# A change to a kernel

A Trainium2 kernel in Tile. Each change is traced through the code before it is run; then its result is given, and at the end why.

## The inputs

From the reference program:

~~~python
D_MODEL = 1024
BATCH = 1
SEQ = 512
DEPTH = 2
N_MIXERS = 2
EXPAND = 2
D_INNER = EXPAND * D_MODEL
M_HEADS = 4
M_HEAD_DIM = D_INNER // M_HEADS
CONV_WIDTH = 4
G_HEADS = 4
G_KEY_DIM = D_INNER // 2
G_KEY_HEAD = G_KEY_DIM // G_HEADS
G_VAL_HEAD = D_INNER // G_HEADS
G_GATE_RANK = 16
G_GATE_TAU = 16.0
G_IN_WIDTH = 2 * G_KEY_DIM + 2 * D_INNER + G_GATE_RANK
CHUNK = 64
NORM_EPS = 1e-6
N_MLSTM_LAYERS = (DEPTH + 1) // 2
N_GLA_LAYERS = DEPTH // 2
kernel_name = 'hybrid_mlstm_gla_sandwich'
_drawn_inputs = setup_inputs
def setup_inputs(seed: int = 0) -> dict:
    key = jax.random.key(seed)
    ks = jax.random.split(key, 24)
    nA, nB, E, D = N_MLSTM_LAYERS, N_GLA_LAYERS, D_INNER, D_MODEL
    def nrm(k, shape, scale=1.0):
        return jax.random.normal(k, shape, jnp.float32) * scale
    f_bias = jnp.linspace(3.0, 6.0, M_HEADS, dtype=jnp.float32)[None, :] + nrm(ks[10], (nA, M_HEADS), 0.1)
    i_bias = nrm(ks[11], (nA, M_HEADS), 0.1)
    return {
        'x': nrm(ks[0], (BATCH, SEQ, D)),
        'pre_norm_w': 1.0 + nrm(ks[1], (DEPTH, D), 0.02),
        'post_norm_w': 1.0 + nrm(ks[2], (DEPTH, D), 0.02),
        'm_w_in': nrm(ks[3], (nA, D, 2 * E), D ** -0.5),
        'm_conv_w': nrm(ks[4], (nA, CONV_WIDTH, E), CONV_WIDTH ** -0.5),
        'm_conv_b': nrm(ks[5], (nA, E), 0.02),
        'm_wq': nrm(ks[6], (nA, M_HEADS, M_HEAD_DIM, M_HEAD_DIM), M_HEAD_DIM ** -0.5),
        'm_wk': nrm(ks[7], (nA, M_HEADS, M_HEAD_DIM, M_HEAD_DIM), M_HEAD_DIM ** -0.5),
        'm_wv': nrm(ks[8], (nA, M_HEADS, M_HEAD_DIM, M_HEAD_DIM), M_HEAD_DIM ** -0.5),
        'm_w_gate': nrm(ks[9], (nA, 3 * E, 2 * M_HEADS), 0.1 * (3 * E) ** -0.5),
        'm_b_gate': jnp.concatenate([i_bias, f_bias], axis=-1),
        'm_norm_w': 1.0 + nrm(ks[12], (nA, E), 0.02),
        'm_skip': 1.0 + nrm(ks[13], (nA, E), 0.02),
        'm_w_out': nrm(ks[14], (nA, E, D), E ** -0.5),
        'g_w_in': nrm(ks[15], (nB, D, G_IN_WIDTH), D ** -0.5),
        'g_w_gate_up': nrm(ks[16], (nB, G_GATE_RANK, G_KEY_DIM), G_GATE_RANK ** -0.5),
        'g_b_gate': nrm(ks[17], (nB, G_KEY_DIM), 0.1),
        'g_norm_w': 1.0 + nrm(ks[18], (nB, E), 0.02),
        'g_w_out': nrm(ks[19], (nB, E, D), E ** -0.5),
    }
def setup_inputs(seed=0):
    import zlib
    import numpy as np
    out = dict(_drawn_inputs(seed))
    spreads = {}
    factors = {}
    for name, (base, spread) in spreads.items():
        noise = np.random.default_rng([zlib.crc32(name.encode()), seed]).standard_normal(out[name].shape)
        drawn = base * np.exp(spread * noise) if base else spread * noise
        out[name] = __import__('jax').numpy.asarray(drawn.astype(out[name].dtype))
    for name, factor in factors.items():
        out[name] = (out[name] * factor).astype(out[name].dtype)
    return out
~~~

## The kernel

This version passes the check below.

~~~python
from contextlib import ExitStack
import numpy as np
import concourse.bass as bass
import concourse.tile as tile
from concourse import mybir
from concourse._compat import with_exitstack
F32 = mybir.dt.float32
F32R = mybir.dt.float32r
I32 = mybir.dt.int32
AF = mybir.ActivationFunctionType
ALU = mybir.AluOpType
AX = mybir.AxisListType
P = 128
T = 512
D = 1024
E = 2048
KD = D // P
KE = E // P
NH = 4
HT = 4
EPS = 1e-6
NEG = -1.0e30
OFF = [0, 512, 896, 1152]
WID = [512, 384, 256, 128]
SW = 1280
PV_PRE = 0
PV_POST = 16
PV_CW = 32
PV_CB = 96
PV_MNW = 112
PV_SKIP = 128
PV_GB = 144
PV_GNW = 152
PV_BI = 168
PV_BF = 169
NPV = 170
@with_exitstack
def tile_mlstm_gla(ctx, tc, xT, pvec, cst, wg, wvT, w_min, w_qk, w_v, w_mout,
                   w_gqk, w_gr, w_gu, w_gv, w_gz, w_gout, outT):
    nc = tc.nc
    PS = bass.MemoryType.PSUM
    cp = ctx.enter_context(tc.tile_pool(name="cp", bufs=1))
    wp = ctx.enter_context(tc.tile_pool(name="wp", bufs=3))
    bp = ctx.enter_context(tc.tile_pool(name="bp", bufs=1))
    tp = ctx.enter_context(tc.tile_pool(name="tp", bufs=1))
    dp = ctx.enter_context(tc.tile_pool(name="dp", bufs=1, space=bass.MemoryType.DRAM))
    pp = ctx.enter_context(tc.tile_pool(name="pp", bufs=1, space=PS))
    NBLK = 16
    def blk(name, dt=F32):
        return bp.tile([P, 4, T], dt, tag="blk", bufs=NBLK, name=name)
    def psum(name):
        return pp.tile([P, T], F32, tag="ps", bufs=7, name=name)
    def tmp(name, dt=F32):
        return tp.tile([P, T], dt, tag="tmp", bufs=5, name=name)
    def mm(out, lhsT, rhs, start, stop):
        nc.tensor.matmul(out, lhsT=lhsT, rhs=rhs, start=start, stop=stop)
    pv = cp.tile([P, NPV], F32, name="pv")
    nc.scalar.dma_start(pv, pvec)
    def col(i, n=1, rows=P):
        return pv[0:rows, i:i + n]
    xs = [blk(f"xs{i}") for i in range(2)]
    xTv = xT.rearrange("(b k p) t -> b p k t", p=P, k=4)
    for i in range(2):
        for j in range(2):
            nc.sync.dma_start(xs[i][:, 2 * j:2 * j + 2, :], xTv[i, :, 2 * j:2 * j + 2, :])
    def load_chunk(src):
        raw = wp.tile([P, 1024], F32, tag="raw", name="raw")
        nc.sync.dma_start(raw, src)
        return raw
    def wchunk(src):
        raw = load_chunk(src)
        hi = wp.tile([P, 1024], F32R, tag="whi", bufs=2, name="whi")
        lo = wp.tile([P, 1024], F32R, tag="wlo", bufs=2, name="wlo")
        nc.scalar.copy(hi, raw)
        nc.vector.tensor_sub(lo, raw, hi.bitcast(F32))
        return hi, lo
    cs = cp.tile([P, 4 * P + 20], F32, name="cs")
    nc.scalar.dma_start(cs, cst)
    ident = cs[:, 0:P]
    ones_f = cs[:, P:2 * P]
    selg = cs[:, 3 * P:4 * P]
    csr = cp.tile([P, 3 * P + 20], F32R, name="csr")
    nc.vector.tensor_copy(csr[:, 0:3 * P], cs[:, 0:3 * P])
    nc.vector.tensor_copy(csr[:, 3 * P:], cs[:, 4 * P:])
    ident_r = csr[:, 0:P]
    ones_r = csr[:, P:2 * P]
    mneg_r = csr[:, 2 * P:3 * P]
    sel_r = csr[:, 3 * P:3 * P + 20]
    epst = cp.tile([P, 1], F32, name="epst")
    nc.vector.memset(epst, EPS)
    def split(hi, lo, src):
        nc.scalar.copy(hi, src)
        nc.vector.tensor_sub(lo, src, hi.bitcast(F32))
    def rstd_from(sumsq_ps, n, out):
        sd = tmp("sd")
        nc.scalar.activation(sd, sumsq_ps, AF.Sqrt, bias=epst, scale=1.0 / n)
        nc.vector.reciprocal(out, sd)
    def sumsq_all(tiles):
        acc = None
        for t in tiles:
            sq = tmp("sq")
            nc.scalar.square(sq, t)
            if acc is None:
                acc = sq
            else:
                nc.vector.tensor_add(acc, acc, sq)
        ps = psum("ssq")
        mm(ps, ones_f, acc, True, True)
        return ps
    def prenorm(srcs, layer):
        ps = sumsq_all(srcs)
        rs = tmp("rs")
        rstd_from(ps, D, rs)
        his = [blk(f"hhi{i}", F32R) for i in range(2)]
        los = [blk(f"hlo{i}", F32R) for i in range(2)]
        for k in range(KD):
            hf = tmp("hf")
            nc.vector.scalar_tensor_tensor(hf, srcs[k], col(PV_PRE + 8 * layer + k), rs,
                                           op0=ALU.mult, op1=ALU.mult)
            split(his[k // 4][:, k % 4, :], los[k // 4][:, k % 4, :], hf)
        hi = [his[k // 4][:, k % 4, :] for k in range(KD)]
        lo = [los[k // 4][:, k % 4, :] for k in range(KD)]
        return hi, lo
    def proj(ps, chunks, rhi, rlo, n=P):
        per = 1024 // n
        tot = len(chunks) * per
        i = 0
        for whi, wlo in chunks:
            for kk in range(per):
                sl = slice(kk * n, (kk + 1) * n)
                mm(ps, whi[:, sl], rhi[i], i == 0, False)
                mm(ps, whi[:, sl], rlo[i], False, False)
                mm(ps, wlo[:, sl], rhi[i], False, i == tot - 1)
                i += 1
    def natural(pss, chunk, base, lhi, llo, total):
        whi, wlo = chunk
        for kk in range(2):
            k = base + kk
            sl = slice(kk * T, (kk + 1) * T)
            for st in range(4):
                tb = slice(st * P, (st + 1) * P)
                mm(pss[st], lhi[k][:, tb], whi[:, sl], k == 0, False)
                mm(pss[st], lhi[k][:, tb], wlo[:, sl], False, False)
                mm(pss[st], llo[k][:, tb], whi[:, sl], False, k == total - 1)
    wgs = cp.tile([P, 48, 8], F32, name="wgs")
    nc.scalar.dma_start(wgs, wg)
    wgr = cp.tile([P, 32, 16], F32R, name="wgr")
    nc.scalar.copy(wgr[:, :, 0:8], wgs[:, 0:32, :])
    nc.vector.tensor_sub(wgr[:, :, 8:16], wgs[:, 0:32, :], wgr[:, :, 0:8].bitcast(F32))
    hhi, hlo = prenorm([xs[k // 4][:, k % 4, :] for k in range(KD)], 0)
    wur = cp.tile([P, 16, 16], F32R, name="wur")
    def gate_fold():
        ps = psum("gf").rearrange("p (a b) -> p a b", b=8)
        for h in range(NH):
            wt = blk("wvt")
            nc.sync.dma_start(wt, wvT[h])
            for kt in range(4):
                for et in range(4):
                    mm(ps[:, 4 * h + kt, :], wt[:, et, kt * P:(kt + 1) * P],
                       wgs[:, 32 + 4 * h + et, :], et == 0, et == 3)
        nc.scalar.copy(wur[:, :, 0:8], ps[:, 0:16, :])
        nc.vector.tensor_sub(wur[:, :, 8:16], ps[:, 0:16, :], wur[:, :, 0:8].bitcast(F32))
    uc_d = dp.tile([NH, P, 4, T], F32, name="uc_d")
    gacc = pp.tile([P, T], F32, tag="gacc", name="gacc")
    gcount = [0]
    def gate_add(w, hi, lo):
        for r in (hi, lo):
            mm(gacc[0:16, :], w, r, gcount[0] == 0, gcount[0] == 95)
            gcount[0] += 1
    A = [tp.tile([P, SW], F32, tag="A", bufs=4, name=f"A{h}") for h in range(NH)]
    V = [None] * NH
    def u_stage(h):
        uhi, ulo = blk(f"uhi{h}", F32R), blk(f"ulo{h}", F32R)
        chi, clo = blk(f"chi{h}", F32R), blk(f"clo{h}", F32R)
        for i in range(4):
            n = 4 * h + i
            ps = psum("u")
            proj(ps, [wchunk(w_min[n])], hhi, hlo)
            split(uhi[:, i, :], ulo[:, i, :], ps)
            c = tmp("conv")
            nc.scalar.activation(c, ps, AF.Identity, bias=col(PV_CB + n), scale=col(PV_CW + 48 + n))
            for j in range(1, 4):
                nc.vector.scalar_tensor_tensor(c[:, j:], ps[:, 0:T - j], col(PV_CW + 16 * (3 - j) + n),
                                               c[:, j:], op0=ALU.mult, op1=ALU.add)
            uc = tmp("uc")
            nc.scalar.activation(uc, c, AF.Silu)
            nc.scalar.dma_start(uc_d[h, :, i, :], uc)
            split(chi[:, i, :], clo[:, i, :], uc)
        l4 = lambda t: [t[:, i, :] for i in range(4)]
        return l4(uhi), l4(ulo), l4(chi), l4(clo)
    def v_stage(h, uhi, ulo):
        pss = [psum(f"v{st}") for st in range(4)]
        for c in range(2):
            natural(pss, wchunk(w_v[2 * h + c]), 2 * c, uhi, ulo, 4)
        for i in range(4):
            gate_add(wur[:, 4 * h + i, :], uhi[i], ulo[i])
        V[h] = blk(f"V{h}")
        for st in range(4):
            vs = tp.tile([P, 1], F32, tag="vs", bufs=4, name="vs")
            vr = tmp("vr")
            nc.scalar.activation(vr, pss[st], AF.Copy, accum_out=vs)
            vm = tp.tile([P, 1], F32, tag="vm", bufs=4, name="vm")
            nc.vector.tensor_scalar_mul(vm, vs, -1.0 / T)
            nc.vector.tensor_scalar_add(V[h][:, st, :], vr, vm)
    def qk_stage(h, chi, clo):
        res = []
        for which in range(2):
            ohi, olo = blk(f"o{which}hi{h}", F32R), blk(f"o{which}lo{h}", F32R)
            for c in range(2):
                whi, wlo = wchunk(w_qk[which, 2 * h + c])
                for e in range(2):
                    i = 2 * c + e
                    ps = psum("qk")
                    for k in range(4):
                        sl = slice(k * 256 + e * P, k * 256 + (e + 1) * P)
                        mm(ps, whi[:, sl], chi[k], k == 0, False)
                        mm(ps, whi[:, sl], clo[k], False, False)
                        mm(ps, wlo[:, sl], chi[k], False, k == 3)
                    split(ohi[:, i, :], olo[:, i, :], ps)
            for i in range(4):
                gate_add(wgr[:, 16 * which + 4 * h + i, :], ohi[:, i, :], olo[:, i, :])
            res += [ohi, olo]
        return res
    def score_stage(h, qhi, qlo, khi, klo):
        for sb in range(4):
            ps = psum("sc")
            ts = slice(sb * P, T)
            sl = slice(sb * P, (sb + 1) * P)
            o = ps[:, 0:WID[sb]]
            for k in range(4):
                mm(o, khi[:, k, sl], qhi[:, k, ts], k == 0, False)
                mm(o, khi[:, k, sl], qlo[:, k, ts], False, False)
                mm(o, klo[:, k, sl], qhi[:, k, ts], False, k == 3)
            nc.scalar.mul(A[h][:, OFF[sb]:OFF[sb] + WID[sb]], o, float(T) ** -0.5)
    prev = None
    for h in range(NH):
        uhi, ulo, chi, clo = u_stage(h)
        if h == 0:
            gate_fold()
        v_stage(h, uhi, ulo)
        if prev is not None:
            score_stage(h - 1, *prev)
        prev = qk_stage(h, chi, clo)
    score_stage(NH - 1, *prev)
    R16 = 16
    rbuf = [blk(f"rbuf{i}") for i in range(3)]
    rcount = [0]
    def rows(name):
        i = rcount[0]
        rcount[0] += 1
        return rbuf[i // 4][0:R16, i % 4, :]
    gs = rows("gs")
    nc.scalar.copy(gs, gacc[0:16, :])
    ips = psum("ips")
    fps = psum("fps")
    mm(ips[0:R16, :], selg[0:16, 0:16], gs, True, True)
    mm(fps[0:R16, :], selg[0:16, 16:32], gs, True, True)
    gi = rows("gi")
    nc.scalar.activation(gi, ips[0:R16, :], AF.Identity, bias=col(PV_BI, rows=R16))
    ab = rows("ab")
    nc.scalar.activation(ab, fps[0:R16, :], AF.Abs, bias=col(PV_BF, rows=R16))
    nc.scalar.activation(ab, ab, AF.Exp, scale=-1.0)
    nc.scalar.activation(ab, ab, AF.Ln, bias=1.0)
    lf = rows("lf")
    nc.vector.tensor_scalar(lf, fps[0:R16, :], scalar1=col(PV_BF, rows=R16), scalar2=0.0,
                            op0=ALU.add, op1=ALU.min)
    nc.vector.tensor_sub(lf, lf, ab)
    br = tp.tile([P, T], F32R, tag="br", name="br")
    nc.vector.memset(br.bitcast(F32), 0.0)
    mrow = rows("mrow")
    nc.vector.tensor_tensor_scan(mrow, lf, gi, 0.0, op0=ALU.add, op1=ALU.max)
    fm = rows("fm")
    nc.vector.tensor_tensor(fm.rearrange("p (b t) -> p b t", t=P), lf.rearrange("p (b t) -> p b t", t=P),
                            selg[0:R16, 32:36].unsqueeze(2).broadcast_to([R16, 4, P]), op=ALU.mult)
    zr = rows("zr")
    nc.vector.memset(zr, 0.0)
    gl = rows("gl")
    nc.vector.tensor_tensor_scan(gl, fm, zr, 0.0, op0=ALU.add, op1=ALU.add)
    ar = rows("ar")
    nc.vector.tensor_sub(ar, gi, gl)
    bb = rows("bb")
    nc.vector.tensor_sub(bb, gl, mrow)
    nc.scalar.copy(br[0:16, :], bb)
    nc.vector.tensor_sub(br[32:48, :], bb, br[0:16, :].bitcast(F32))
    nc.scalar.copy(br[64:80, :], mrow)
    nc.vector.tensor_sub(br[96:112, :], mrow, br[64:80, :].bitcast(F32))
    aps = psum("aps")
    for sb in range(4):
        nc.tensor.transpose(aps[:, sb * R16:(sb + 1) * R16], ar[:, sb * P:(sb + 1) * P], ident[0:R16, 0:R16])
    ac = cp.tile([P, 4 * R16], F32, name="ac")
    nc.vector.tensor_copy(ac, aps[:, 0:4 * R16])
    zs = [None] * NH
    yhi = [None] * NH
    ylo = [None] * NH
    def z_stage(h, srcs, rhi, rlo):
        zt = blk(f"z{h}")
        for i in range(4):
            ps = psum("z")
            proj(ps, [wchunk(srcs[i])], rhi, rlo)
            nc.scalar.activation(zt[:, i, :], ps, AF.Silu)
        return zt
    def split_scores(h):
        shi = blk("shi", F32R).rearrange("p a b -> p (a b)")[:, 0:SW]
        slo = blk("slo", F32R).rearrange("p a b -> p (a b)")[:, 0:SW]
        split(shi, slo, A[h])
        return shi, slo
    def prep(h):
        w = blk("w").rearrange("p a b -> p (a b)")[:, 0:SW]
        for sb in range(4):
            ps = psum("dm")
            j = 4 * h + sb
            mm(ps[:, 0:WID[sb]], sel_r[0:112, j:j + 1].broadcast_to([112, P]), br[0:112, sb * P:T], True, False)
            mm(ps[:, 0:P], ident_r, mneg_r, False, True)
            nc.scalar.activation(w[:, OFF[sb]:OFF[sb] + WID[sb]], ps[:, 0:WID[sb]], AF.Exp,
                                 bias=ac[:, sb * R16 + j:sb * R16 + j + 1])
        nc.vector.tensor_mul(A[h], A[h], w)
        shi, slo = split_scores(h)
        mps = psum("mps")
        mm(mps, sel_r[0:112, 16 + h:17 + h].broadcast_to([112, P]), br[0:112, :], True, True)
        em = tmp("em")
        nc.scalar.activation(em, mps, AF.Exp, scale=-1.0)
        den = psum("den")
        for sb in range(4):
            sl = slice(OFF[sb], OFF[sb] + WID[sb])
            mm(den[:, sb * P:T], ones_r, shi[:, sl], sb == 0, False)
            mm(den[:, sb * P:T], ones_r, slo[:, sl], False, sb == 3)
        ad = tmp("ad")
        nc.scalar.activation(ad, den, AF.Abs)
        nc.vector.tensor_max(em, em, ad)
        rd = tmp("rd")
        nc.vector.reciprocal(rd, em)
        vhi, vlo = blk("vhi", F32R), blk("vlo", F32R)
        split(vhi, vlo, V[h])
        return shi, slo, vhi, vlo, rd
    def attend(ps, shi, slo, vhi, vlo, vt):
        vs = slice(vt * P, (vt + 1) * P)
        for sb in range(4):
            sl = slice(OFF[sb], OFF[sb] + WID[sb])
            o = ps[:, sb * P:T]
            mm(o, vhi[:, sb, vs], shi[:, sl], sb == 0, False)
            mm(o, vhi[:, sb, vs], slo[:, sl], False, False)
            mm(o, vlo[:, sb, vs], shi[:, sl], False, sb == 3)
    def m_head(h, shi, slo, vhi, vlo, rd):
        hc = blk(f"hc{h}")
        uc = blk(f"ucr{h}")
        nc.sync.dma_start(uc, uc_d[h])
        for vt in range(4):
            ps = psum("num")
            attend(ps, shi, slo, vhi, vlo, vt)
            nc.vector.tensor_mul(hc[:, vt, :], ps, rd)
        ps = sumsq_all([hc[:, vt, :] for vt in range(4)])
        rs = tmp("rsm")
        rstd_from(ps, T, rs)
        yhi[h], ylo[h] = blk(f"yhi{h}", F32R), blk(f"ylo{h}", F32R)
        for vt in range(4):
            n = 4 * h + vt
            y = hc[:, vt, :]
            nc.vector.scalar_tensor_tensor(y, y, col(PV_MNW + n), rs, op0=ALU.mult, op1=ALU.mult)
            nc.vector.scalar_tensor_tensor(y, uc[:, vt, :], col(PV_SKIP + n), y, op0=ALU.mult, op1=ALU.add)
            nc.vector.tensor_mul(y, y, zs[h][:, vt, :])
            split(yhi[h][:, vt, :], ylo[h][:, vt, :], y)
    zsrc = lambda h: [w_min[16 + 4 * h + i] for i in range(4)]
    zs[0] = z_stage(0, zsrc(0), hhi, hlo)
    pr = prep(0)
    for h in range(NH):
        if h + 1 < NH:
            zs[h + 1] = z_stage(h + 1, zsrc(h + 1), hhi, hlo)
        m_head(h, *pr)
        if h + 1 < NH:
            pr = prep(h + 1)
    def out_proj(src):
        os_ = [blk(f"os{i}") for i in range(2)]
        rh = [yhi[k // 4][:, k % 4, :] for k in range(KE)]
        rl = [ylo[k // 4][:, k % 4, :] for k in range(KE)]
        for n in range(KD):
            ps = psum("op")
            proj(ps, [wchunk(src[2 * n]), wchunk(src[2 * n + 1])], rh, rl)
            nc.scalar.copy(os_[n // 4][:, n % 4, :], ps)
        return os_
    def post(os_, xr, layer):
        ot = [os_[k // 4][:, k % 4, :] for k in range(KD)]
        xt = [xr[k // 4][:, k % 4, :] for k in range(KD)]
        ps = sumsq_all(ot)
        rs = tmp("rsp")
        rstd_from(ps, D, rs)
        for k in range(KD):
            nc.vector.scalar_tensor_tensor(ot[k], ot[k], col(PV_POST + 8 * layer + k), rs,
                                           op0=ALU.mult, op1=ALU.mult)
            nc.vector.tensor_add(xt[k], xt[k], ot[k])
        return xt
    xr = [blk(f"xr{i}") for i in range(2)]
    for i in range(2):
        nc.sync.dma_start(xr[i], xTv[i])
    os_ = out_proj(w_mout)
    x1 = post(os_, xr, 0)
    x1_d = dp.tile([2, P, 4, T], F32, name="x1_d")
    for i in range(2):
        nc.scalar.dma_start(x1_d[i], xr[i])
    hhi, hlo = prenorm(x1, 1)
    wgrr = cp.tile([P, 8, 16], F32, name="wgrr")
    nc.scalar.dma_start(wgrr, w_gr)
    wrst = cp.tile([P, 8, 3, 2, 16], F32R, name="wrst")
    for g in range(3):
        nc.scalar.copy(wrst[:, :, g, 0, :], wgrr)
        nc.vector.tensor_sub(wrst[:, :, g, 1, :], wgrr, wrst[:, :, g, 0, :].bitcast(F32))
    gur = blk("gur").rearrange("p a b -> p (a b)")[0:96, 0:1024]
    for g in range(6):
        nc.scalar.dma_start(gur[16 * g:16 * (g + 1), :], w_gu)
    guw = blk("guw", F32R).rearrange("p a b -> p (a b)")[0:96, 0:1024]
    nc.scalar.copy(guw, gur)
    nc.vector.tensor_sub(guw[64:96, :], gur[64:96, :], guw[64:96, :].bitcast(F32))
    rps = psum("rps")
    for k in range(KD):
        lw = wrst[:, k].rearrange("p a b c -> p (a b c)")
        mm(rps[0:96, :], lw, hhi[k], k == 0, False)
        mm(rps[0:96, :], lw, hlo[k], False, k == KD - 1)
    rst = tp.tile([96, T], F32R, tag="br", name="rst")
    nc.scalar.copy(rst, rps[0:96, :])
    nc.vector.tensor_sub(rst[32:64, :], rps[32:64, :], rst[32:64, :].bitcast(F32))
    G = [blk(f"G{i}") for i in range(2)]
    nref = cp.tile([P, 8], F32, name="nref")
    pref = cp.tile([P, 8], F32, name="pref")
    for j in range(8):
        ps = psum("gu")
        mm(ps, guw[:, j * P:(j + 1) * P], rst, True, True)
        ax = tmp("ax")
        nc.scalar.activation(ax, ps, AF.Abs, bias=col(PV_GB + j))
        mn = tmp("mn")
        nc.vector.tensor_scalar(mn, ps, scalar1=col(PV_GB + j), scalar2=0.0, op0=ALU.add, op1=ALU.min)
        nc.scalar.activation(ax, ax, AF.Exp, scale=-1.0)
        nc.scalar.activation(ax, ax, AF.Ln, bias=1.0)
        g = G[j // 4][:, j % 4, :]
        nc.vector.tensor_tensor_scan(g, mn, ax, 0.0, op0=ALU.add, op1=ALU.subtract)
        nc.vector.tensor_scalar_mul(nref[:, j:j + 1], g[:, T - 1:T], -1.0 / 32.0)
        nc.vector.tensor_scalar_mul(pref[:, j:j + 1], g[:, T - 1:T], 1.0 / 32.0)
    A = [tp.tile([P, SW], F32, tag="A", bufs=4, name=f"GA{h}") for h in range(NH)]
    qraw = [blk(f"qr{i}") for i in range(2)]
    kraw = [blk(f"kr{i}") for i in range(2)]
    def gqk(h):
        sq = blk(f"sqk{h}")
        for which in range(2):
            raws = (qraw, kraw)[which]
            for i in range(2):
                j = 2 * h + i
                r = raws[j // 4][:, j % 4, :]
                g = G[j // 4][:, j % 4, :]
                e = tmp("e")
                if which == 0:
                    nc.scalar.activation(e, g, AF.Exp, scale=1.0 / 16, bias=nref[:, j:j + 1])
                else:
                    nc.scalar.activation(e, g, AF.Exp, scale=-1.0 / 16, bias=pref[:, j:j + 1])
                ps = psum("gqk")
                proj(ps, [wchunk(w_gqk[which, j])], hhi, hlo)
                nc.scalar.copy(r, ps)
                nc.vector.tensor_mul(sq[:, 2 * which + i, :], r, e)
        return sq
    def gscore(h, sq):
        for sb in range(4):
            ps = psum("gsc")
            o = ps[:, 0:WID[sb]]
            for i in range(2):
                mm(o, sq[:, 2 + i, sb * P:(sb + 1) * P], sq[:, i, sb * P:T], i == 0, i == 1)
            nc.scalar.mul(A[h][:, OFF[sb]:OFF[sb] + WID[sb]], o, 1.0 / 16)
            d = A[h][:, OFF[sb]:OFF[sb] + P]
            nc.gpsimd.affine_select(d, d, pattern=[[1, P]], compare_op=ALU.is_ge, fill=0.0, base=0,
                                    channel_multiplier=-1)
    prevs = None
    for h in range(NH):
        cur = gqk(h)
        if prevs is not None:
            gscore(h - 1, prevs)
        prevs = cur
    gscore(NH - 1, prevs)
    def gv(h):
        pss = [psum(f"gv{st}") for st in range(4)]
        for c in range(4):
            natural(pss, wchunk(w_gv[h, c]), 2 * c, hhi, hlo, 8)
        vhi, vlo = blk("gvhi", F32R), blk("gvlo", F32R)
        for st in range(4):
            split(vhi[:, st, :], vlo[:, st, :], pss[st])
        return vhi, vlo
    def g_head(h, shi, slo, vhi, vlo):
        pt = blk(f"pt{h}")
        acc = None
        for vt in range(4):
            n = 4 * h + vt
            ps = psum("o")
            attend(ps, shi, slo, vhi, vlo, vt)
            nc.vector.scalar_tensor_tensor(pt[:, vt, :], ps, col(PV_GNW + n), zs[h][:, vt, :],
                                           op0=ALU.mult, op1=ALU.mult)
            sq = tmp("gsq")
            nc.scalar.square(sq, ps)
            if acc is None:
                acc = sq
            else:
                nc.vector.tensor_add(acc, acc, sq)
        sp = psum("gss")
        mm(sp, ones_f, acc, True, True)
        rs = tmp("rsg")
        rstd_from(sp, T, rs)
        yhi[h], ylo[h] = blk(f"gyhi{h}", F32R), blk(f"gylo{h}", F32R)
        for vt in range(4):
            y = pt[:, vt, :]
            nc.vector.tensor_mul(y, y, rs)
            split(yhi[h][:, vt, :], ylo[h][:, vt, :], y)
    for h in range(NH):
        vh = gv(h)
        ss = split_scores(h)
        zs[h] = z_stage(h, [w_gz[4 * h + i] for i in range(4)], hhi, hlo)
        g_head(h, *ss, *vh)
    xr = [blk(f"xf{i}") for i in range(2)]
    for i in range(2):
        nc.sync.dma_start(xr[i], x1_d[i])
    os_ = out_proj(w_gout)
    xf = post(os_, xr, 1)
    outv = outT.rearrange("(k p) t -> k p t", p=P)
    for k in range(KD):
        nc.sync.dma_start(outv[k], xf[k])
def _host(inputs):
    a = {k: np.ascontiguousarray(np.asarray(v)) for k, v in inputs.items()}
    cc = np.ascontiguousarray
    out = {}
    out["xT"] = cc(a["x"].reshape(T, D).T)
    pm = lambda v: v.reshape(-1, P).T
    c1 = lambda v: np.concatenate([np.repeat(v, 4), np.zeros(P - 16, np.float32)])[:, None]
    bg = a["m_b_gate"].reshape(8)
    out["pvec"] = cc(np.concatenate([
        pm(a["pre_norm_w"]), pm(a["post_norm_w"]), pm(a["m_conv_w"]), pm(a["m_conv_b"]),
        pm(a["m_norm_w"]), pm(a["m_skip"]), pm(a["g_b_gate"]), pm(a["g_norm_w"]),
        c1(bg[:4]), c1(bg[4:])], axis=1))
    cst = np.zeros((P, 4 * P + 20), np.float32)
    cst[:, 0:P] = np.eye(P)
    cst[:, P:2 * P] = 1.0
    s, t = np.meshgrid(np.arange(P), np.arange(P), indexing="ij")
    cst[:, 2 * P:3 * P] = np.where(t < s, NEG, 0.0)
    for h in range(4):
        for sb in range(4):
            j = 4 * h + sb
            for base in (0, 8):
                cst[base + h, 3 * P + j] = 1.0
                cst[base + 4 + h, 3 * P + 16 + j] = 1.0
            cst[j, 3 * P + 32:3 * P + 36] = (np.arange(4) >= sb)
            cst[j, 4 * P + j] = 1.0
            cst[32 + j, 4 * P + j] = 1.0
        cst[64 + 4 * h, 4 * P + 16 + h] = 1.0
        cst[96 + 4 * h, 4 * P + 16 + h] = 1.0
    out["cst"] = cst
    out["wg"] = cc(a["m_w_gate"].reshape(48, P, 8).transpose(1, 0, 2))
    wv = a["m_wv"].reshape(4, 512, 512)
    out["wvT"] = cc(wv.transpose(0, 2, 1).reshape(4, 4, P, 512).transpose(0, 2, 1, 3))
    colc = lambda w, kt, n: cc(w.reshape(kt, P, w.shape[1] // n, n).transpose(2, 1, 0, 3).reshape(-1, P, kt * n))
    rowc = lambda w: cc(w.reshape(w.shape[0] // 256, 2, P, w.shape[1]).transpose(0, 2, 1, 3).reshape(-1, P, 1024))
    out["w_min"] = colc(a["m_w_in"].reshape(D, 2 * E), 8, P)
    out["w_qk"] = np.stack([np.concatenate([colc(a[n].reshape(4, 512, 512)[h], 4, 256) for h in range(4)])
                            for n in ("m_wq", "m_wk")])
    out["w_v"] = np.concatenate([rowc(wv[h]) for h in range(4)])
    outc = lambda w: cc(w.reshape(2, 8, P, 8, P).transpose(3, 0, 2, 1, 4).reshape(16, P, 1024))
    out["w_mout"] = outc(a["m_w_out"].reshape(E, D))
    gw = a["g_w_in"].reshape(D, 6160)
    out["w_gqk"] = np.stack([colc(gw[:, 0:1024], 8, P), colc(gw[:, 1024:2048], 8, P)])
    out["w_gr"] = cc(gw[:, 6144:].reshape(8, P, 16).transpose(1, 0, 2))
    out["w_gu"] = cc(a["g_w_gate_up"].reshape(16, 1024))
    out["w_gv"] = np.stack([rowc(cc(gw[:, 2048 + 512 * h:2048 + 512 * (h + 1)])) for h in range(4)])
    out["w_gz"] = colc(gw[:, 4096:6144], 8, P)
    out["w_gout"] = outc(a["g_w_out"].reshape(E, D))
    return {k: cc(v) for k, v in out.items()}
_INS = ["xT", "pvec", "cst", "wg", "wvT", "w_min", "w_qk", "w_v", "w_mout",
        "w_gqk", "w_gr", "w_gu", "w_gv", "w_gz", "w_gout"]
def kernel(**inputs):
    import concourse.bacc as bacc
    from concourse.bass_utils import run_bass_kernel_spmd
    host = _host(inputs)
    nc = bacc.Bacc("TRN2", target_bir_lowering=False, num_devices=1)
    arrays, args = {}, []
    for name in _INS:
        arr = host[name]
        arrays[f"in_{name}"] = arr
        args.append(nc.dram_tensor(f"in_{name}", arr.shape, mybir.dt.from_np(arr.dtype), kind="ExternalInput").ap())
    args.append(nc.dram_tensor("out_dram", (D, T), F32, kind="ExternalOutput").ap())
    with tile.TileContext(nc) as tc:
        tile_mlstm_gla(tc, *args)
    r = run_bass_kernel_spmd(nc, [arrays], core_ids=[0])
    return np.ascontiguousarray(r.results[0]["out_dram"].T).reshape(1, T, D)
~~~

## The check

Each version is built for the chip and then run in the instruction-level simulator with its race detector on. The run must end, and the outputs must be finite and agree with the reference within bounds. A version can fail by a data race, a semaphore race, a deadlock, NaN or inf, wrong values, a read of memory that it has not written, or a refusal by the build. The simulator fills memory that was never written with NaN and refuses most reads of bytes that still belong to an earlier tile. Tile gives a tile its slot at its first write; tiles of one tag take their slots in the order in which the code first writes them, while other ready work may be reordered; a deadlock over slots is found when the kernel is built. The race detector takes semaphore waits and drains, with what follows from them, as order. Queue order serves between TensorE's matmuls and transposes, except in the row-tile case below; on another engine it does not order a compute instruction's write after an earlier compute instruction's read, whatever the distance. It also counts as data races, when nothing orders them, two engines on one PSUM bank and 32-partition quadrant, reads included; two matmuls from different row tiles of one tiling mode into one bank and quadrant; and two Pool instructions in which different Q7 cores both read or both write the same 16 partitions, the cores being counted from each operand's start partition. A wait on an engine's compute instruction covers its earlier compute instructions. Most reads of SBUF or PSUM bytes last written under another tensor's name are refused, padding included.

## Change 1, to the kernel above

~~~diff
--- before.py
+++ after.py
@@ -34,9 +34,53 @@
 PV_BI = 168
 PV_BF = 169
 NPV = 170
+MAX_HALF = 32.0
+def exact_scores(nc, A, G, qraw, kraw, blk, psum, tmp, mm, lvl_masks):
+    masks = blk("masks", I32).rearrange("p a b -> p (a b)")[:, 0:8 * P]
+    nc.sync.dma_start(masks, lvl_masks)
+    for h in range(NH):
+        nc.vector.memset(A[h], 0.0)
+        for lv, half in enumerate([256, 128, 64, 32, 16, 8, 4, 2, 1, 0]):
+            sq = blk("lsq")
+            for i in range(2):
+                j = 2 * h + i
+                g, q, k = (z[j // 4][:, j % 4, :] for z in (G, qraw, kraw))
+                if half == 0:
+                    nc.vector.tensor_copy(sq[:, i, :], q)
+                    nc.vector.tensor_copy(sq[:, 2 + i, :], k)
+                    continue
+                e = tmp("le")
+                gb = g.rearrange("p (b t) -> p b t", t=2 * half)
+                nc.vector.tensor_sub(e.rearrange("p (b t) -> p b t", t=2 * half), gb,
+                                     gb[:, :, half - 1:half].broadcast_to(list(gb.shape)))
+                nc.scalar.activation(e, e, AF.Abs)
+                nc.scalar.activation(e, e, AF.Exp, scale=-1.0 / 16)
+                nc.vector.tensor_mul(sq[:, i, :], q, e)
+                nc.vector.tensor_mul(sq[:, 2 + i, :], k, e)
+            if half >= P:
+                for sb in range(4):
+                    s0 = sb * P
+                    if s0 % (2 * half) >= half:
+                        continue
+                    t0 = s0 - s0 % (2 * half) + half
+                    ps = psum("lv")
+                    for i in range(2):
+                        mm(ps[:, 0:half], sq[:, 2 + i, s0:s0 + P], sq[:, i, t0:t0 + half], i == 0, i == 1)
+                    a0 = OFF[sb] + t0 - s0
+                    nc.scalar.mul(A[h][:, a0:a0 + half], ps[:, 0:half], 1.0 / 16)
+                continue
+            m = masks[:, (lv - 2) * P:(lv - 1) * P]
+            for sb in range(4):
+                ps = psum("lv")
+                sl = slice(sb * P, (sb + 1) * P)
+                for i in range(2):
+                    mm(ps[:, 0:P], sq[:, 2 + i, sl], sq[:, i, sl], i == 0, i == 1)
+                sc = tmp("lsc")
+                nc.scalar.mul(sc[:, 0:P], ps[:, 0:P], 1.0 / 16)
+                nc.vector.copy_predicated(A[h][:, OFF[sb]:OFF[sb] + P], m, sc[:, 0:P])
 @with_exitstack
 def tile_mlstm_gla(ctx, tc, xT, pvec, cst, wg, wvT, w_min, w_qk, w_v, w_mout,
-                   w_gqk, w_gr, w_gu, w_gv, w_gz, w_gout, outT):
+                   w_gqk, w_gr, w_gu, w_gv, w_gz, w_gout, lvl_masks, outT):
     nc = tc.nc
     PS = bass.MemoryType.PSUM
     cp = ctx.enter_context(tc.tile_pool(name="cp", bufs=1))
@@ -471,6 +515,17 @@
             gscore(h - 1, prevs)
         prevs = cur
     gscore(NH - 1, prevs)
+    mx = cp.tile([P, 1], F32, name="mx")
+    nc.vector.reduce_max(mx, nref, axis=AX.X)
+    mxp = psum("mxp")
+    nc.tensor.transpose(mxp[0:1, 0:P], mx, ident)
+    mx1 = cp.tile([1, 1], F32, name="mx1")
+    nc.vector.reduce_max(mx1, mxp[0:1, 0:P], axis=AX.X)
+    wide = cp.tile([1, 1], I32, name="wide")
+    nc.vector.tensor_scalar(wide, mx1, scalar1=MAX_HALF, scalar2=None, op0=ALU.is_gt)
+    flag = nc.values_load(wide[0:1, 0:1], min_val=0, max_val=1)
+    with tc.If(flag):
+        exact_scores(nc, A, G, qraw, kraw, blk, psum, tmp, mm, lvl_masks)
     def gv(h):
         pss = [psum(f"gv{st}") for st in range(4)]
         for c in range(4):
@@ -563,9 +618,14 @@
     out["w_gv"] = np.stack([rowc(cc(gw[:, 2048 + 512 * h:2048 + 512 * (h + 1)])) for h in range(4)])
     out["w_gz"] = colc(gw[:, 4096:6144], 8, P)
     out["w_gout"] = outc(a["g_w_out"].reshape(E, D))
+    lm = np.zeros((8, P, P), np.int32)
+    for i, half in enumerate([64, 32, 16, 8, 4, 2, 1]):
+        lm[i] = (s // (2 * half) == t // (2 * half)) & (s % (2 * half) < half) & (t % (2 * half) >= half)
+    lm[7] = s == t
+    out["lvl_masks"] = lm.transpose(1, 0, 2).reshape(P, 8 * P)
     return {k: cc(v) for k, v in out.items()}
 _INS = ["xT", "pvec", "cst", "wg", "wvT", "w_min", "w_qk", "w_v", "w_mout",
-        "w_gqk", "w_gr", "w_gu", "w_gv", "w_gz", "w_gout"]
+        "w_gqk", "w_gr", "w_gu", "w_gv", "w_gz", "w_gout", "lvl_masks"]
 def kernel(**inputs):
     import concourse.bacc as bacc
     from concourse.bass_utils import run_bass_kernel_spmd
~~~

### Trace

**Step 1. The hunks.**
- Module level: `MAX_HALF` and `exact_scores`. It takes `blk` slots for `masks` and `lsq`, `tmp` slots for `le` and `lsc`, and `ps` banks for `lv`. It writes `A[h]` and reads `G`, `qraw`, `kraw`.
- Signature: `lvl_masks` is added before `outT`.
- After the last `gscore`: `mx`, `mx1` and `wide` in pool `cp`, one `ps` bank `mxp`, a register load, and `tc.If(flag)` around the call.
- `_host`: int32 `lm` [8,128,128], stored as [128,1024].
- `_INS`: the name is appended.

**Step 2. Are the arguments aligned?** `_INS` ends with `w_gout`, `lvl_masks`, and `out_dram` is appended afterwards. The signature ends with `w_gout, lvl_masks, outT`. They match. The host's `s` and `t` come from the earlier `np.meshgrid`. The loops after it bind `h`, `sb`, `j`, `base`, so both are still [128,128]. The comparisons joined by `&` are parenthesised except the first, which sits in its own parentheses. The transpose to (128, 8, 128) and reshape give [128,1024] int32, and the final `cc(v)` makes it contiguous.

**Step 3. Is the flag computed from written bytes with legal operands?** `nref` is [128,8]. The loop `for j in range(8)` writes columns 0 to 7 before `reduce_max(mx, nref, axis=AX.X)`, so every byte read is written. `nc.tensor.transpose(mxp[0:1, 0:P], mx, ident)` has an F32 [128,1] input, a [128,128] identity from `cs`, and a [1,128] output in 512 bytes of one bank. The contraction is over 128 partitions and the shapes agree. VectorE reads one PSUM input, `mxp[0:1, 0:P]`, exactly the written row, and writes `mx1` [1,1]. The comparison with an fp32 immediate gives 0 or 1, stored as int32, both exact. `values_load` then reads four bytes of `wide`, whose only writer is that comparison. The wait between them is Tile's tracked dependency; `wide` is never overwritten, so no later write can race the register reads.

**Step 4. Space.** `cp` gains three tiles of 32 bytes. In bytes per partition:
- `blk` 16×8192 = 131072
- `wp` 12288+8192+8192 = 28672
- `tp` 10240+20480+256+2048 = 33024
- `cp` about 13024

The total is about 205792, and 96 more gives about 205888. The usable size is about 208 KiB, so about 7,000 remain. PSUM is still seven `ps` banks plus `gacc`.

**Step 5. Can `blk` slots deadlock around the conditional?** At the call the live tiles are `hhi` 2, `hlo` 2, `G` 2, `qraw` 2, `kraw` 2, making 10. The mLSTM `yhi`/`ylo` end with `out_proj(w_mout)`, `xr` ends with the `x1_d` store and `prenorm`, `gur` ends with the copy and subtraction into `guw`, and `guw` ends with the `gu` matmuls. The last `sqk3` ends with `gscore(3)`, before the block in code order. `masks` makes 11. `lsq` rotates through the remaining five, each released after its level's matmuls. Inside one level, `le` dies within its `i` trip and `lsc` after its `copy_predicated`. `lv` dies after the scaled copy, and seven banks rotate. After the block `gvhi`, `gvlo`, `shi`, `slo`, `z`, `pt`, `gyhi`, `gylo` arrive, once `G`, `qraw`, `kraw` and `masks` are free. `G`, `qraw` and `kraw` are written before the If and last read inside it, so their release must wait for its end.
For the tail: head 3 holds `hhi`/`hlo` 4, `yhi`/`ylo` of heads 0 to 2 6, and at most six of its own before its y tiles, 16 in all. At `gyhi3`, the score and value tiles have ended after attend and z after the products, which frees slots. `G` and the raws do not reach this point, so the count is unaltered. No cycle appears.

**Step 6. Is the branch taken on these inputs?** `nref` is −g[T−1]/32, with g the sum of 512 log-sigmoids. The pre-activation has a standard deviation near 1 and a bias near 0.1, so each term averages about −0.8: 512×0.8/32 ≈ 13. Channels with a larger gain or a common component from the first layer might reach about 20. The threshold is 32. The flag is therefore expected to be 0, and `A` keeps what `gscore` wrote.

**Step 7. Does the body build, and is it right if taken?** The build traces it regardless.
- Level 0, `half`=256: `gb` is [128,1,512], and the reference column 255 is broadcast to the same shape. sb=0 gives t0=256 and a0=256..512. sb=1 gives t0=256, a0=512+128=640..896, ending exactly at `OFF[2]`. sb=2 is skipped, since 256%512 is not below 256.
- Level 1, `half`=128: sb=0 gives a0=128. sb=2 gives t0=384 and a0=1024..1152, ending at `OFF[3]`.
- Level 2, `half`=64: the mask slice is 0:128. Level 8, `half`=1: mask slice 768:896, view [128,256,2]. Level 9, `half`=0: mask slice 896:1024, the diagonal plane `lm[7]`.

Could a pair be missed or counted twice? Each s<t splits at exactly one level, and both stores overwrite. The decay is exp(−|g_t−g_ref|/16)·exp(−|g_s−g_ref|/16), which for a decreasing g equals exp((g_t−g_s)/16). The 1/16 score scale matches `gscore`. `copy_predicated` takes an int32 mask, F32 data and an F32 output, all in SBUF from partition 0, so its quadrants agree. `sc[:, 0:P]` is written before it is read. Matmul operands are F32 on both sides, and the widest output is 256 columns. `masks` is an SBUF DMA with dim 0 as partitions.

**Step 8. Ordering around the If.** `gscore(3)` ends with ScalarE and GpSimd writes on `A[3]`. The block's first writer is VectorE `memset(A[h], 0.0)`, and afterwards `split_scores` reads `A[h]`. All are tile accesses that Tile tracks, on both paths. In the skipped case, waits on body instructions must still be satisfied; that is Tile's own handling of a conditional, whose instructions cannot be interleaved with outside ones. The printed lines place no manual semaphore there. Whether `tc.If` accepts a bare register value instead of a comparison is not shown by the code; the value is bounded to 0..1. The Trainium skill does not say.

**Step 9. Does the copy of `q` and `k` at `half` 0 leave unwritten parts?** `sq` has four rows: i=0 writes 0 and 2, i=1 writes 1 and 3. All are filled before the matmuls read them.

**Step 10. Weighing.** No certain fault was found. The remaining risks are the form of `tc.If(flag)` and the bookkeeping of slots whose last readers are in a skipped body. The riskiest new access is the register read of `wide`. It is closed by `nc.vector.tensor_scalar(wide, mx1, ...)`, its sole writer, with Tile's tracked dependency. The version is forecast to pass, most likely with the branch not taken.

Verdict before the run: it passes the check (chance of passing: 82 in 100).

### Result

The version deadlocked.

~~~text
DeadlockException: Deadlock detected!
Tile whi_6141 (needed by I-6143, InstTensorCopy from kernel.py::118) is waiting for a slot of tag 'whi' (without tag= or offset=, a tile's tag is its name) of pool 'wp' (bufs=2); all of that tag's slots are held by whi_6081, whi_6111.
Tile raw_6247 (needed by I-6248, InstDMACopy from kernel.py::112) is waiting for a slot of tag 'raw' (without tag= or offset=, a tile's tag is its name) of pool 'wp' (bufs=3); all of that tag's slots are held by raw_6139, raw_6169, raw_6215.
Tile masks_4749 (needed by I-4748, BassTileConditionalBlock from kernel.py::527) is waiting for a slot of tag 'blk' of pool 'bp' (bufs=16); only 10 of that tag's slots are held (by G0_3982, G1_3983, hhi0_3907, hhi1_3908, hlo0_3909, hlo1_3910, kr0_4080, kr1_4081, qr0_4078, qr1_4079), but this control-flow block can't start until as many are free as its body uses.
If the tiles on a line above must be live at the same time, raise bufs= for their tag or give some of them another tag.
  line 640, in kernel: with tile.TileContext(nc) as tc:
~~~

## Trying a fix

The block at `with tc.If(flag)` cannot start: `masks_4749` is refused while ten of the 16 `blk` slots are held by `hhi`, `hlo`, `G`, `qr` and `kr`. These tiles are read by the body or after it, so waiting cannot free them, and six slots remain. The body makes `masks` plus `sq = blk("lsq")` at ten levels of four heads, 41 tiles. Step 5 let `lsq` rotate through the remaining five, but by the message this control-flow block can't start until as many of the tag's slots are free as its body uses, and the body makes far more new `blk` tiles than the six that are free. The `whi` and `raw` lines are likely `gv` and `z_stage` loads queued behind the block. One repair is to bound the body's new `blk` tiles to six. More `bufs` does not fit: one slot costs 8192 bytes, and about 7,000 remain. One `lsq` made before the loops suffices. No `tmp` or `ps` tile lives across the block.

~~~diff
--- before.py
+++ after.py
@@ -39,8 +39,8 @@
     masks = blk("masks", I32).rearrange("p a b -> p (a b)")[:, 0:8 * P]
     nc.sync.dma_start(masks, lvl_masks)
+    sq = blk("lsq")
     for h in range(NH):
         nc.vector.memset(A[h], 0.0)
         for lv, half in enumerate([256, 128, 64, 32, 16, 8, 4, 2, 1, 0]):
-            sq = blk("lsq")
             for i in range(2):
                 j = 2 * h + i
~~~

The body now makes two `blk` tiles, `masks` and `sq`, against six free slots. Each level rewrites all four rows of `sq`, and Tile makes those writes wait for the previous level's matmuls. Space is unchanged. Remaining risks are the `tmp` and `ps` demands, which should be met once earlier tiles end, and the lowering of `tc.If(flag)`, which the deadlock hid. A pass is likely. Chance of passing: 80 in 100.

The patched version passed the check.

The run confirms that a body with one `masks` and one `lsq` tile lets the build order the block; the patched version was not run on a chip. It does not show how many free slots the unpatched body needed, nor whether the branch was taken. The patch cures the fault and keeps the whole change. It adds order inside the branch: a level's writes to a row of `sq` must wait for the previous level's matmuls on it.

## Why change 1 failed

The message states the deciding rule here, in its own words: this control-flow block "can't start until as many are free as its body uses". The code does not print it.

Before the change these lines held no conditional block. Each tile took its slot at its own first write, one at a time, so a long run of requests on one tag could rotate through a few slots as earlier tiles ended.

On a chip. The build stops while the instructions are being ordered, so no program exists and nothing reaches a chip.

The trace in hindsight. Step 5 went wrong: "`lsq` rotates through the remaining five, each released after its level's matmuls". It counted tiles live at once, as in straight code, and took no account of the slots that must be free before the block can start. Step 8 says that the instructions of a conditional cannot be interleaved with outside ones, but the trace never applied that to slots. Setting the body's requests on tag `blk` beside the tiles that stay live into the block would have exposed the danger, though the reservation rule appears only in the message.

Step 5's "No cycle appears" is therefore false. Step 10 touched on slot bookkeeping but tied it to a skipped body, and named the read of `wide` the riskiest new access; its forecast of a pass was wrong. Step 2 is wrong that the first comparison is an exception, since all three stand in parentheses; its conclusion about the mask holds. The form `tc.If(flag)`, its other worry, passed in the patched version. Step 4's total of 205792 bytes recounts correctly, but capacity was not the issue. Whether the branch body computes correctly, as step 7 argues, is not shown by a pass in which the branch may not have been taken.

To carry over. When the body of a control-flow block, such as `tc.If`, requests tiles from a tag shared with tiles that stay live past the block and that the body does not use, such as `hhi` and `hlo` here, compare the slots free at its start with all the new tiles that the whole body makes, not with its peak of simultaneously live tiles. Scratch made once and rewritten keeps the body's use small; scratch first written before the block and passed in takes no new slot there, but it already holds one when the block starts. Creating the tile earlier is not enough, since Tile gives the slot at the first write.
